# A change to a kernel

A Trainium2 kernel in Tile. Each change is traced through the code before it is run; then its result is given, and at the end why.

## The inputs

From the reference program:

~~~python
D_MODEL = 2048
BATCH = 1
SEQ = 256
DEPTH = 2
N_MIXERS = 3
HEAD_DIM = 64
ROPE_DIM = HEAD_DIM // 4
ROPE_THETA = 500000.0
NORM_EPS = 1e-5
A_HEADS = D_MODEL // HEAD_DIM
A_KV_HEADS = A_HEADS // 8
A_GROUP = A_HEADS // A_KV_HEADS
A_WIDTH = A_HEADS * HEAD_DIM
A_KV_WIDTH = A_KV_HEADS * HEAD_DIM
A_IN = 2 * A_WIDTH + 2 * A_KV_WIDTH
A_WINDOW = 128
A_QBLOCK = 128
B_HEADS = D_MODEL // HEAD_DIM
B_KV_GROUPS = 4
B_GROUP = B_HEADS // B_KV_GROUPS
B_WIDTH = B_HEADS * HEAD_DIM
B_KV_WIDTH = B_KV_GROUPS * HEAD_DIM
B_N_BRANCH = 3
B_IN = 2 * B_WIDTH + 6 * B_KV_WIDTH + B_N_BRANCH * B_HEADS
CMP_BLOCK = 32
CMP_STRIDE = 16
CMP_HIDDEN = 4 * HEAD_DIM
SLC_BLOCK = 64
SLC_TOPK = 16
B_WINDOW = 512
B_QBLOCK = 64
WIN_QBLOCK = 128
C_WIDTH = D_MODEL
C_IN = 4 * C_WIDTH
CONV_WIDTH = 3
N_A = (DEPTH + 2) // N_MIXERS
N_B = (DEPTH + 1) // N_MIXERS
N_C = DEPTH // N_MIXERS
kernel_name = "hybrid_swa_nsa_shortconv_trunk"
~~~

The reference program's inputs, by name, type and shape:

~~~text
x: float32 [1, 256, 2048]
positions: int32 [1, 256]
norm_w: float32 [2, 2048]
final_norm_w: float32 [2048]
a_w_in: float32 [1, 2048, 4608]
a_sinks: float32 [1, 32]
a_w_out: float32 [1, 2048, 2048]
b_w_in: float32 [1, 2048, 5728]
b_cmp_k_pos: float32 [1, 32, 64]
b_cmp_k_w1: float32 [1, 2048, 256]
b_cmp_k_w2: float32 [1, 256, 64]
b_cmp_v_pos: float32 [1, 32, 64]
b_cmp_v_w1: float32 [1, 2048, 256]
b_cmp_v_w2: float32 [1, 256, 64]
b_w_out: float32 [1, 2048, 2048]
c_w_in: float32 [0, 2048, 8192]
c_conv_w: float32 [0, 3, 2048]
c_w_out: float32 [0, 2048, 2048]
~~~

## The kernel

This version passes the check below. Parts that the changes do not touch are left out, as marked.

~~~python
import math
from collections import deque
from contextlib import ExitStack
import numpy as np
import concourse.bass as bass
import concourse.tile as tile
from concourse import mybir
from concourse._compat import with_exitstack
F32 = mybir.dt.float32
F32R = mybir.dt.float32r
I32 = mybir.dt.int32
AF = mybir.ActivationFunctionType
OP = mybir.AluOpType
AX = mybir.AxisListType
P = 128
D = 2048
KT = D // P
NT = 2
S = NT * P
NG = 4
HPG = 8
HD = 64
NB = 512
EPS = 1e-5
NEG = -3.0e38
FLOOR = -1.0e38
NC_CMP = 15
CH = 256
KEYS_B = 2 * S + 16
INV_FREQ = [1.0, 0.1939227432012558, 0.03760603070259094, 0.007292664609849453,
            0.0014142135623842478, 0.00027424818836152554, 5.3182957344688475e-05,
            1.0313385246263351e-05]
MAGIC = 12582912.0
TWO_PI = (6.28125, 0.0019350051879882812, 3.019916050561733e-07)
@with_exitstack
def trunk(ctx: ExitStack, tc: tile.TileContext, x, positions, norm_w, final_norm_w,
          a_w_in, a_sinks, a_w_out, b_w_in, kc_pos, kc_w1, kc_w2, vc_pos, vc_w1, vc_w2,
          b_w_out, consts, out):
    nc = tc.nc
    PE, ACT, DVE, POOL, SP = nc.tensor, nc.scalar, nc.vector, nc.gpsimd, nc.sync
    sb = ctx.enter_context(tc.tile_pool(name="sb", bufs=1))
    pp = ctx.enter_context(tc.tile_pool(name="pp", bufs=1, space=bass.MemoryType.PSUM))
    def acc_bank(name):
        return pp.tile([P, NB], F32, tag="acc", name=name, bufs=3)
    def s_bank(name):
        return pp.tile([P, NB], F32, tag="s", name=name, bufs=2)
    def t_bank(name, dt=F32):
        return pp.tile([P, 4, P], dt, tag="t", name=name, bufs=2)
    def dram(ap, off, pattern):
        return bass.AP(tensor=ap.tensor, offset=ap.offset + off, ap=pattern)
    def copy(out, in_, scale=1.0):
        ACT.activation(out, in_, AF.Copy, scale=scale)
    pos_i = sb.tile([P, NT], I32, name="pos_i")
    POOL.dma_start(pos_i, dram(positions, 0, [[1, P], [P, NT]]))
    cst = sb.tile([P, P + 8], F32, name="cst")
    SP.dma_start(cst, dram(consts, 0, [[CW, P], [1, P + 8]]))
    ident = cst[:, 0:P]
    xt = [sb.tile([P, D], F32, name=f"x{t}") for t in range(NT)]
    for h in range(2):
        for t in range(NT):
            SP.dma_start(xt[t][:, h * 1024:(h + 1) * 1024],
                         dram(x, t * P * D + h * 1024, [[D, P], [1, 1024]]))
        if h == 0:
            nw = sb.tile([32, 512], F32, tag="q32", name="nw", bufs=2)[:, 0:P]
            SP.dma_start(nw, dram(norm_w, 0, [[P, 32], [1, P]]))
    sinks = sb.tile([P, 32], F32, name="sinks")
    POOL.dma_start(sinks, dram(a_sinks, 0, [[0, P], [1, 32]]))
    identr = sb.tile([P, P], F32R, name="identr")
    DVE.tensor_copy(identr, ident)
    nhalf = sb.tile([P, 1], F32, name="nhalf")
    DVE.memset(nhalf, -0.5)
    posf = sb.tile([P, NT], F32, name="posf")
    DVE.tensor_copy(posf, pos_i)
    ang = sb.tile([P, NT, 8], F32, name="ang")
    for t in range(NT):
        DVE.tensor_scalar(ang[:, t], cst[:, P:P + 8], posf[:, t:t + 1], None, op0=OP.mult)
    red = sb.tile([P, 2, NT, 8], F32, name="red")
    rnd = sb.tile([P, 2, NT, 8], F32, name="rnd")
    for i, shift in enumerate((0.0, 0.25)):
        DVE.tensor_scalar(rnd[:, i], ang, 1.0 / (2.0 * math.pi), shift, op0=OP.mult, op1=OP.add)
        DVE.tensor_scalar(rnd[:, i], rnd[:, i], MAGIC, None, op0=OP.add)
        DVE.tensor_scalar(rnd[:, i], rnd[:, i], -MAGIC, None, op0=OP.add)
        src = ang
        for c in TWO_PI:
            DVE.scalar_tensor_tensor(red[:, i], rnd[:, i], -c, src, op0=OP.mult, op1=OP.add)
            src = red[:, i]
        if i:
            DVE.tensor_scalar(red[:, i], red[:, i], math.pi / 2, None, op0=OP.add)
    lim = float(np.nextafter(np.float32(math.pi), np.float32(0)))
    DVE.tensor_scalar(red, red, lim, -lim, op0=OP.min, op1=OP.max)
    cs = sb.tile([P, NT, 2, 8], F32, name="cs")
    sn = sb.tile([P, NT, 2, 8], F32, name="sn")
# ... lines 93 to 96 left out
    mask = sb.tile([P, 4, P], F32, name="mask")
    mask_c = sb.tile([P, NT, 16], F32, name="mask_c")
    for m in (mask, mask_c):
        POOL.memset(m, 0.0)
    for m in (mask[:, 0], mask[:, 2]):
        POOL.affine_select(out=m, in_=m, pattern=[[-1, P]], compare_op=OP.is_ge, fill=NEG,
                           base=0, channel_multiplier=1)
    POOL.affine_select(out=mask[:, 3], in_=mask[:, 3], pattern=[[1, P]], compare_op=OP.is_ge,
                       fill=NEG, base=-1, channel_multiplier=-1)
    for t in range(NT):
        POOL.affine_select(out=mask_c[:, t], in_=mask_c[:, t], pattern=[[-16, 16]],
                           compare_op=OP.is_ge, fill=NEG, base=P * t - 31, channel_multiplier=1)
    mflat = mask.rearrange("p a b -> p (a b)")
    nsink = sb.tile([P, 32], F32, name="nsink")
    DVE.tensor_scalar(nsink, sinks, -1.0, None, op0=OP.mult)
    gT = sb.tile([P, 32], F32, name="gT")
    tb = t_bank("nwT")
    PE.transpose(tb[:, 0, 0:32], nw, ident[0:32, 0:32])
    copy(gT, tb[:, 0, 0:32])
    urgent, queue = deque(), deque()
    state = {"credit": 0.0, "rate": 0.0}
    flags = set()
    def run_one():
        if urgent:
# ... lines 121 to 132 left out
    def background():
        state["credit"] = min(state["credit"] + state["rate"], 2 * state["rate"] + 200)
        while state["credit"] > 0:
            c = run_one()
            if c is None:
                state["credit"] = min(state["credit"], 0.0)
                return
            state["credit"] -= c
    def need(flag):
        while flag not in flags:
            c = run_one()
            assert c is not None, flag
    def new_hT():
        return (sb.tile([P, KT, S], F32R, tag="hT_hi", name="hT_hi"),
                sb.tile([P, KT, S], F32R, tag="hT_lo", name="hT_lo"))
    ssq = [sb.tile([P, NT, 4], F32, name=f"ssq{i}") for i in range(3)]
    rms = [sb.tile([P, NT], F32, name=f"r{i}") for i in range(3)]
    rq = [sb.tile([P, NT], F32, name=f"rq{i}") for i in range(2)]
    rh = [sb.tile([P, NT], F32, name=f"rh{i}") for i in range(2)]
    rbc = sb.tile([P, S], F32, name="rbc")
    def square(i, t, j):
        junk = sb.tile([P, NB], F32, tag="q32", name="junk", bufs=2)
        ACT.activation(junk, xt[t][:, j * NB:(j + 1) * NB], AF.Square, accum_out=ssq[i][:, t, j:j + 1])
    def rstd(i):
        ms = sb.tile([P, NT], F32, tag="ms", name="ms", bufs=2)
        DVE.tensor_reduce(ms, ssq[i], AX.X, OP.add)
        DVE.tensor_scalar(ms, ms, 1.0 / D, EPS, op0=OP.mult, op1=OP.add)
        POOL.tensor_tensor(out=rms[i], in0=ms, in1=nhalf.to_broadcast([P, NT]), op=OP.pow)
    def scales(i):
        rstd(i)
        DVE.tensor_scalar(rq[i], rms[i], HD ** -0.5, None, op0=OP.mult)
        DVE.tensor_scalar(rh[i], rms[i], 0.5, None, op0=OP.mult)
    def scale_rows(i):
        tb = t_bank("rbc")
        for t in range(NT):
            PE.transpose(tb[:, t, :], rh[i][:, t:t + 1].to_broadcast([P, P]), ident)
        copy(rbc, tb[:, 0:2, :].rearrange("p a b -> p (a b)"))
    def hT_col(i, hT, t, j):
        tb = t_bank("xT")
        for k in range(4):
            kt = 4 * j + k
            PE.transpose(tb[:, k, :], xt[t][:, kt * P:(kt + 1) * P], ident)
        for k in range(4):
            kt = 4 * j + k
            g = gT[:, i * KT + kt:i * KT + kt + 1]
            hi = hT[0][:, kt, t * P:(t + 1) * P]
            copy(hi, tb[:, k, :], scale=g)
            DVE.scalar_tensor_tensor(hT[1][:, kt, t * P:(t + 1) * P], tb[:, k, :], g, hi.bitcast(F32),
                                     op0=OP.mult, op1=OP.subtract)
    steps = []
    class Step:
        pass
    def load(st):
        raw = sb.tile([P, 1024], F32, tag="raw", name="raw", bufs=4)
        st.raw = raw
        st.dma(raw)
    def split(st):
        n = st.cols
        st.hi = sb.tile([P, 1024], F32R, tag="w_hi", name="w_hi", bufs=3)
        st.lo = sb.tile([P, 1024], F32R, tag="w_lo", name="w_lo", bufs=3)
        copy(st.hi[:, 0:n], st.raw[:, 0:n])
        DVE.tensor_sub(st.lo[:, 0:n], st.raw[:, 0:n], st.hi[:, 0:n])
    def w_dma(w, row0, nk, col0, ncol, width):
        def dma(raw):
            SP.dma_start(raw[:, 0:nk * ncol].rearrange("p (k n) -> p k n", k=nk),
                         dram(w, row0 * width + col0, [[width, P], [P * width, nk], [1, ncol]]))
        return dma
    def add_steps(w, width, col0, kind, act, post, before=None):
        blk = {}
        def mk(i):
            st = Step()
            st.cols = 1024
            st.dma = w_dma(w, i * 2 * P, 2, col0, NB, width)
            def half(b):
                if before:
                    before(i)
                hT = act()
                if i == 0:
                    blk[b] = acc_bank(f"acc{b}")
                ps = blk[b]
                for kk in range(2):
                    kt = 2 * i + kk
                    wh, wl = (w_[:, kk * NB:(kk + 1) * NB] for w_ in (st.hi, st.lo))
                    for pi, (ai, w_) in enumerate(((0, wh), (0, wl), (1, wh))):
                        first = kt == 0 and pi == 0
                        last = kt == KT - 1 and pi == 2
                        if kind == "tok":
                            PE.matmul(ps, hT[ai][:, kt, b * P:(b + 1) * P], w_, start=first, stop=last)
                        else:
                            for f in range(2):
                                fc = (2 * b + f) * P
                                PE.matmul(ps[:, f * S:(f + 1) * S], w_[:, fc:fc + P], hT[ai][:, kt, :],
                                          start=first and f == 0, stop=last, skip_group_check=True)
                if i == KT // 2 - 1:
                    post(b, ps)
            st.halves = [lambda: half(0), lambda: half(1)]
            return st
        for i in range(KT // 2):
            steps.append(mk(i))
    def rope(v, t, nh):
        tmp = sb.tile([P, 2, HPG, 16], F32, tag="rope", name="rope")
        a, b = tmp[:, 0, 0:nh, :], tmp[:, 1, 0:nh, :]
        def bc(tab, lo, n):
            return tab[:, t].rearrange("p a b -> p (a b)")[:, None, lo:lo + n].to_broadcast([P, nh, n])
        POOL.tensor_tensor(out=a, in0=v[:, :, 0:16], in1=bc(cs, 0, 16), op=OP.mult)
        POOL.tensor_tensor(out=b[:, :, 0:8], in0=v[:, :, 8:16], in1=bc(sn, 0, 8), op=OP.mult)
        POOL.tensor_tensor(out=b[:, :, 8:16], in0=v[:, :, 0:8], in1=bc(sn, 8, 8), op=OP.mult)
        POOL.tensor_tensor(out=v[:, :, 0:16], in0=a, in1=b, op=OP.add)
    qs = {}
    def post_q(layer, g):
        def post(t, ps):
            q32 = sb.tile([P, HPG, HD], F32, tag="q32", name="q32", bufs=2)
            copy(q32.rearrange("p h d -> p (h d)"), ps, scale=rq[layer][:, t:t + 1])
            rope(q32, t, HPG)
            s = sb.tile([P, HPG, 2, HD], F32R, tag="qs", name="qs", bufs=2)
            copy(s[:, :, 0, :], q32)
            DVE.tensor_sub(s[:, :, 1, :], q32, s[:, :, 0, :])
            qs[layer, g, t] = s
            flags.add(("q", layer, g, t))
        return post
    def q_transposed(layer, g, t):
        s = qs.pop((layer, g, t))
        qT = sb.tile([P, HPG, P], F32R, tag="qT", name="qT", bufs=2)
        for h in range(2):
            tb = t_bank("qT", F32R)
            for i in range(4):
                PE.transpose(tb[:, i, :], s[:, 4 * h + i].rearrange("p a d -> p (a d)"), identr)
            copy(qT[:, 4 * h:4 * h + 4, :], tb.bitcast(F32))
            yield 230.0
        return qT
    def key_stack(k32, n, name):
        s = sb.tile([P, 2, NG, 2, HD], F32R, tag="qs", name=name, bufs=2)
        src = k32[0:n, :, None, :].to_broadcast([n, NG, 2, HD])
        copy(s[0:n, 0], src)
        DVE.tensor_sub(s[0:n, 1], src, s[0:n, 0])
        return s
    def keys_to(kT, s, off):
        for hl in range(2):
            tb = t_bank("kT", F32R)
            for g in range(NG):
                PE.transpose(tb[:, g, :], s[:, hl, g].rearrange("p a d -> p (a d)"), identr)
            copy(kT[:, :, hl, off:off + P], tb.bitcast(F32))
            yield 230.0
    def post_kv(layer, kT, offs, vt):
        def post(t, ps):
            k32 = sb.tile([P, HPG, HD], F32, tag="q32", name="k32", bufs=2)[:, 0:NG]
            copy(k32.rearrange("p h d -> p (h d)"), ps[:, 0:256], scale=rms[layer][:, t:t + 1])
            DVE.tensor_scalar(vt()[:, t, :], ps[:, 256:512], rms[layer][:, t:t + 1], None, op0=OP.mult)
            rope(k32, t, NG)
            s = key_stack(k32, P, "kstack")
            urgent.append(keys_to(kT(), s, offs[t]))
        return post
    us = {}
    def post_z(layer, g):
        def post(b, ps):
            if b == 0:
                us[layer, g] = sb.tile([P, 4, S], F32, tag="u", name="u", bufs=2)
            u = us[layer, g][:, 2 * b:2 * b + 2, :]
            DVE.tensor_tensor(u, ps.rearrange("p (a b) -> p a b", a=2),
                              rbc[:, None, :].to_broadcast([P, 2, S]), op=OP.mult)
            th = sb.tile([P, 2, S], F32, tag="q32", name="th", bufs=2)
            ACT.activation(th, u, AF.Tanh)
            DVE.scalar_tensor_tensor(u, th, 1.0, u, op0=OP.add, op1=OP.mult)
            if b == 1:
                flags.add(("z", layer, g))
        return post
    def new_aT():
        return (sb.tile([P, KT, S], F32R, tag="aT_hi", name="aT_hi"),
                sb.tile([P, KT, S], F32R, tag="aT_lo", name="aT_lo"))
    def finalize(layer, g, t, pv, aT):
        while ("z", layer, g) not in flags:
            yield None
        u = us[layer, g][:, :, t * P:(t + 1) * P]
        DVE.tensor_tensor(u, u, pv, op=OP.mult)
        hi = aT[0][:, 4 * g:4 * g + 4, t * P:(t + 1) * P]
        copy(hi, u)
        DVE.tensor_sub(aT[1][:, 4 * g:4 * g + 4, t * P:(t + 1) * P], u, hi)
        flags.add(("a", layer, g, t))
        yield 0.0
    def evac(i, out, in_):
        if i % 2:
            DVE.tensor_copy(out, in_)
        else:
            copy(out, in_)
    def pt_tile():
        return sb.tile([P, 4, P], F32, tag="pt", name="pt", bufs=4)
    def pv_pair(pv, v, pts, first, last):
        for par in range(2):
            PE.matmul(pv[par * HD:(par + 1) * HD], v, pts[par], start=first, stop=last)
    def a_scores(g, t, kT, qT, par, sm, nm, den):
# ... lines 323 to 340 left out
        es = sb.tile([P, 4], F32, tag="es", name="es", bufs=2)
# ... lines 342 to 344 left out
        DVE.tensor_tensor(den, den, es, op=OP.add)
        DVE.reciprocal(den, den)
        POOL.tensor_tensor(out=sm[0][:, :, 0:n], in0=sm[0][:, :, 0:n],
                           in1=den[:, :, None].to_broadcast([P, 4, n]), op=OP.mult)
        yield 0.0
    def p_transposed(sms, br, off, k):
        pts = []
        for par in range(2):
            tb = t_bank("pT")
            for i in range(4):
                PE.transpose(tb[:, i, :], sms[par][br][:, i, off:off + P], ident)
            pt = pt_tile()
            evac(par + k, pt, tb)
            pts.append(pt)
            yield 440.0
        return pts
    def sm_tile():
        return sb.tile([P, 4, S], F32, tag="sm", name="sm", bufs=4)
    def pv_blocks(sms, blocks, pv, close):
        prev = None
        for k, (br, off, v) in enumerate(blocks):
            pts = yield from p_transposed(sms, br, off, k)
            if prev:
                pv_pair(pv, *prev, prev_first, False)
                yield 900.0
            prev, prev_first = (v, pts), k == 0
        pv_pair(pv, *prev, prev_first, close)
        yield 900.0
    def zip_pieces(a, b):
        live = [x_ for x_ in (a, b) if x_ is not None]
        while live:
            for x_ in list(live):
                try:
                    yield next(x_)
                except StopIteration:
                    live.remove(x_)
    def pv_bank():
        return pp.tile([P, 4, P], F32, tag="pv", name="pv", bufs=1)
    def a_front(g, t, kT, box):
        while ("q", 0, g, t) not in flags:
            yield None
        qT = yield from q_transposed(0, g, t)
        sms = []
        for par in range(2):
            sm = [sm_tile()]
            nm = sb.tile([P, 4], F32, tag="nm", name="nm", bufs=4)
            den = sb.tile([P, 4], F32, tag="den", name="den", bufs=4)
            yield from a_scores(g, t, kT, qT, par, sm, nm, den)
            sms.append(sm)
        box.append(sms)
    def a_back(g, t, vt, sms, aT):
        pv = pv_bank()
        gs = slice(g * HD, (g + 1) * HD)
        yield from pv_blocks(sms, [(0, i * P, vt[:, t - i, gs]) for i in range(t + 1)], pv, True)
        yield from finalize(0, g, t, pv, aT)
    def pipeline(units, front, back):
        prev = None
        for u in units + [None]:
            box = []
            fr = front(*u, box) if u else None
            bk = back(*prev[0], prev[1]) if prev else None
            yield from zip_pieces(fr, bk)
            prev = (u, box[0]) if u else None
    A_IN = a_w_in.shape[2]
    hT0 = new_hT()
    kTA = sb.tile([P, NG, 2, KEYS_B], F32R, tag="kT", name="kTA")
    vA = sb.tile([P, NT, NG * HD], F32, tag="va", name="vA")
    aTA = new_aT()
    def first_block(i):
        if i not in first_done:
            first_done.add(i)
            j = i // 2 + 1
            if j < 4:
                hT_col(0, hT0, i % 2, j)
            for t, jj in {0: [(0, 0), (0, 1)], 1: [(1, 0), (1, 1)], 2: [(0, 2), (0, 3)], 3: [(1, 2), (1, 3)]}.get(i, []):
                square(0, t, jj)
            if i == 4:
                scales(0)
            if i == 5:
                scale_rows(0)
    first_done = set()
    add_steps(a_w_in[0], A_IN, 2048, "tok", lambda: hT0,
              post_kv(0, lambda: kTA, (P, 0), lambda: vA), before=first_block)
    for g in range(NG):
        add_steps(a_w_in[0], A_IN, g * NB, "tok", lambda: hT0, post_q(0, g))
        add_steps(a_w_in[0], A_IN, 2560 + g * NB, "feat", lambda: hT0, post_z(0, g))
    nA = len(steps)
    hT1 = []
    def out_before(layer):
        def before(i):
            for t in range(NT):
                need(("a", layer, i // 2, t))
        return before
    def hT_gen(j):
        for t in range(NT):
            hT_col(1, hT1[0], t, j)
            yield 440.0
        flags.add(("hT", j))
        if j == 3:
            scales(1)
            yield 0.0
            scale_rows(1)
            yield 220.0
    def post_out_a(j):
        def post(t, ps):
            cols = slice(j * NB, (j + 1) * NB)
            DVE.tensor_tensor(xt[t][:, cols], ps, xt[t][:, cols], op=OP.add)
            square(1, t, j)
            if t == NT - 1:
                if not hT1:
                    hT1.append(new_hT())
                urgent.append(hT_gen(j))
        return post
    for j in range(4):
        add_steps(a_w_out[0], D, j * NB, "tok", lambda: aTA, post_out_a(j),
                  before=out_before(0) if j == 0 else None)
    nA_out = len(steps)
    B_IN = b_w_in.shape[2]
    hT_b = lambda: hT1[0]
    lay = {}
    def b_tiles():
        lay["kT"] = sb.tile([P, NG, 2, KEYS_B], F32R, tag="kT", name="kTB")
        lay["vs"] = sb.tile([P, NT, NG * HD], F32, tag="va", name="vs")
        lay["vw"] = sb.tile([P, NT, NG * HD], F32, tag="vw", name="vw")
        lay["kc"] = [room(NG * P).rearrange("p (g u) -> p g u", g=NG) for _ in range(2)]
        lay["vbd"] = sb.tile([P, NG, P], F32R, tag="vbd", name="vbd")
        lay["gate"] = sb.tile([P, NT, 3, 32], F32, tag="gate", name="gate")
        DVE.memset(lay["kT"][:, :, :, 271:272].bitcast(F32), 0.0)
        DVE.memset(lay["vbd"].bitcast(F32), 0.0)
    def kc_gen(t, s):
        for kind in range(2):
            tb = t_bank("kcT")
            for g in range(NG):
                PE.transpose(tb[:, g, :], s[:, kind * NG + g].rearrange("p a d -> p (a d)"), ident)
            for par in range(2):
                rows = slice(par * HD, (par + 1) * HD)
                evac(par, lay["kc"][kind][rows, :, t * HD:(t + 1) * HD], tb[rows, :, par::2])
            yield 440.0
        if t == NT - 1:
            for kind in range(2):
                yield from mlp_inputs(kind)
    def post_kc(t, ps):
        if t == 0:
            b_tiles()
        s = sb.tile([P, 2 * NG, 2, HD], F32, tag="qs", name="kcdup", bufs=2)
        DVE.tensor_scalar(s, ps.rearrange("p (a d) -> p a d", d=HD)[:, :, None, :].to_broadcast([P, 2 * NG, 2, HD]),
                          rms[1][:, t:t + 1], None, op0=OP.mult)
        urgent.append(kc_gen(t, s))
    mlp = {}
    POS = {0: kc_pos, 1: vc_pos}
    W1 = {0: kc_w1, 1: vc_w1}
    W2 = {0: kc_w2, 1: vc_w2}
    def room(n, rows=P):
        o = mlp["used"]
        mlp["used"] += n
        return mlp["room"][0:rows, o:o + n]
    def mlp_loads():
        mlp["X"] = sb.tile([P, KT * S], F32R, tag="aT_hi", name="X")
        mlp["room"] = sb.tile([P, KT * S], F32, tag="aT_lo", name="room")
        mlp["used"] = 0
        for kind in range(2):
            mlp["pos", kind] = room(P, KT)
            POOL.dma_start(mlp["pos", kind], dram(POS[kind], 0, [[P, KT], [1, P]]))
            mlp["w2", kind] = room(2 * HD).rearrange("p (a d) -> p a d", a=2)
            POOL.dma_start(mlp["w2", kind], dram(W2[kind], 0, [[HD, P], [P * HD, 2], [1, HD]]))
        mlp["fold"] = room(60, 122)
        POOL.dma_start(mlp["fold"], dram(consts, P + 8, [[CW, 122], [1, 60]]))
        mlp["sel"] = room(NG * HD, 60).rearrange("p (a d) -> p a d", a=NG)
        POOL.dma_start(mlp["sel"], dram(consts, P + 68, [[CW, 60], [HD, NG], [1, HD]]))
    def mlp_inputs(kind):
        tb = t_bank("posT")
        PE.transpose(tb[:, 0, 0:KT], mlp["pos", kind], ident[0:KT, 0:KT])
        X = mlp["X"][:, kind * 2048:kind * 2048 + KT * 122].rearrange("p (k m) -> p k m", k=KT)
        posT = tb[:, 0, 0:KT]
        copy(X[:, :, 60], posT)
        DVE.tensor_sub(X[:, :, 121], posT, X[:, :, 60])
        kcT = lay["kc"][kind]
        for g in range(NG):
            base = kcT[:, g, :]
            src = bass.AP(tensor=base.tensor, offset=base.offset, ap=[base.ap[0], [1, KT], [8, NC_CMP]])
            hi = X[:, :, g * NC_CMP:(g + 1) * NC_CMP]
            copy(hi, src)
            DVE.tensor_sub(X[:, :, 61 + g * NC_CMP:61 + (g + 1) * NC_CMP], src, hi)
            if g % 2:
                yield 60.0
        mlp["X", kind] = X
        flags.add(("X", kind))
        yield 0.0
    def mlp_tail(kind, ps):
        H = room(CH)
        copy(H[0:122], ps[0:122, 0:CH])
        yield 0.0
        tb = t_bank("hid")
        for ut in range(2):
            PE.matmul(tb[:, ut, 0:60], H[0:122, ut * P:(ut + 1) * P], mlp["fold"], start=True, stop=True)
        xg, x3 = (room(120).rearrange("p (a b) -> p a b", a=2) for _ in range(2))
        copy(xg, tb[:, 0:2, 0:60])
        DVE.tensor_tensor(x3, xg, xg, op=OP.mult)
        DVE.tensor_scalar(x3, x3, 0.044715, 1.0, op0=OP.mult, op1=OP.add)
        DVE.tensor_tensor(x3, x3, xg, op=OP.mult)
        ACT.activation(x3, x3, AF.Tanh, scale=math.sqrt(2.0 / math.pi))
        DVE.tensor_scalar(xg, xg, 0.5, None, op0=OP.mult)
        DVE.scalar_tensor_tensor(xg, x3, 1.0, xg, op0=OP.add, op1=OP.mult)
        yield 220.0
        yield 0.0
        tb = t_bank("cmp")
        for ut in range(2):
            PE.matmul(tb[0:60, 0, 0:HD], xg[:, ut, :], mlp["w2", kind][:, ut, :], start=ut == 0, stop=ut == 1)
        c32 = room(HD, 60)
        copy(c32, tb[0:60, 0, 0:HD])
        yield 220.0
        if kind == 0:
            s = sb.tile([P, 1024], F32R, tag="qs", name="cstack", bufs=2)[0:60, 0:256].rearrange(
                "p (a b d) -> p a b d", a=2, b=2)
            src = c32[:, None, :].to_broadcast([60, 2, HD])
            copy(s[:, 0], src)
            DVE.tensor_sub(s[:, 1], src, s[:, 0])
            yield 0.0
            tb = t_bank("ckT", F32R)
            for hl in range(2):
                PE.transpose(tb[:, hl, 0:60], s[:, hl].rearrange("p a d -> p (a d)"), identr[0:60, 0:60])
            for hl in range(2):
                copy(lay["kT"][:, :, hl, 256:271],
                     tb[:, hl, 0:60].bitcast(F32).rearrange("p (g c) -> p g c", g=NG))
            yield 110.0
            flags.add("kcmp")
        else:
            yield 0.0
            tb = t_bank("vsel")
            for g in range(NG):
                for b in range(2):
                    PE.matmul(tb[b * HD:(b + 1) * HD, g, 0:HD], mlp["sel"][:, g, :], c32, start=True, stop=True)
            vh = sb.tile([P, 1024], F32R, tag="qs", name="vh", bufs=2)[:, 0:256].rearrange("p (g d) -> p g d", g=NG)
            copy(vh, tb[:, :, 0:HD])
            for b in range(2):
                for hl in range(2):
                    rows = slice(b * HD + hl * 32, b * HD + hl * 32 + 32)
                    o = lay["vbd"][rows, :, b * HD:(b + 1) * HD]
                    if hl == 0:
                        copy(o, vh[rows].bitcast(F32))
                    else:
                        DVE.tensor_sub(o, tb[rows, :, 0:HD], vh[rows])
            yield 900.0
            flags.add("vcmp")
    def add_mlp(kind):
        box = {}
        def mk(i):
            st = Step()
            st.cols = 1024
            st.dma = w_dma(W1[kind][0], i * 4 * P, 4, 0, CH, CH)
            def half(b):
                if i == 0 and b == 0:
                    need(("X", kind))
                    box["ps"] = acc_bank("mlp")
                X = mlp["X", kind]
                ps = box["ps"]
                for kk in (2 * b, 2 * b + 1):
                    kt = 4 * i + kk
                    for pi, w_ in enumerate((st.hi, st.lo)):
                        PE.matmul(ps[0:122, 0:CH], X[:, kt, :], w_[:, kk * CH:(kk + 1) * CH],
                                  start=kt == 0 and pi == 0, stop=kt == KT - 1 and pi == 1)
                if i == 3 and b == 1:
                    urgent.append(mlp_tail(kind, ps))
            st.halves = [lambda: half(0), lambda: half(1)]
            return st
        for i in range(4):
            steps.append(mk(i))
    def gate_gen(g32):
        tb = t_bank("gate")
        for t in range(NT):
            PE.transpose(tb[:, t, 0:96], g32[:, t * P:(t + 1) * P], ident[0:96, 0:96])
        for t in range(NT):
            o = lay["gate"][:, t].rearrange("p a b -> p (a b)")
            ACT.activation(o, tb[:, t, 0:96], AF.Tanh, scale=rh[1][:, t:t + 1])
        DVE.tensor_scalar(lay["gate"], lay["gate"], 0.5, 0.5, op0=OP.mult, op1=OP.add)
        flags.add("gate")
        yield 220.0
    def add_gates():
        box = {}
# ... lines 624 to 627 left out
            def half(b):
                if i == 0 and b == 0:
                    box["ps"] = acc_bank("gates")
                ps, hT = box["ps"], hT_b()
                for kk in range(4 * b, 4 * b + 4):
                    kt = 8 * i + kk
                    wh, wl = (w_[:, kk * 96:(kk + 1) * 96] for w_ in (st.hi, st.lo))
                    for pi, (ai, w_) in enumerate(((0, wh), (0, wl), (1, wh))):
                        PE.matmul(ps[0:96, 0:S], w_, hT[ai][:, kt, :], start=kt == 0 and pi == 0,
                                  stop=kt == KT - 1 and pi == 2)
                if i == 1 and b == 1:
                    g32 = room(S, 96)
                    copy(g32, ps[0:96, 0:S])
                    urgent.append(gate_gen(g32))
# ... lines 642 to 645 left out
    def b_before(i):
        if i % 2 == 0:
            need(("hT", i // 2))
    def b_add(col, kind, post, before=None):
        add_steps(b_w_in[0], B_IN, col, kind, hT_b, post, before=before)
    aTB = []
# ... lines 652 to 699 left out
    def cmp_softmax(g, t, sc):
        mx = sb.tile([P, HPG], F32, tag="mx", name="mx")
        DVE.tensor_reduce(mx, sc, AX.X, OP.max)
        DVE.tensor_scalar(mx, mx, FLOOR, None, op0=OP.max)
# ... lines 704 to 709 left out
        POOL.tensor_tensor(out=sc, in0=sc, in1=mx[:, :, None].to_broadcast([P, HPG, 16]), op=OP.mult)
        pc = sb.tile([P, HPG, 2, 2, 16], F32R, tag="pc", name="pc")
        src = sc[:, :, None, :].to_broadcast([P, HPG, 2, 16])
# ... lines 713 to 715 left out
    def b_front(g, t, box):
        while ("q", 1, g, t) not in flags or "kcmp" not in flags or "gate" not in flags:
            yield None
        qT = yield from q_transposed(1, g, t)
        sms = []
        sc = sb.tile([P, HPG, 16], F32, tag="sc", name="sc", bufs=2)
        for par in range(2):
            sm = [sm_tile() for _ in range(2)]
            nm = sb.tile([P, 2, 4], F32, tag="nmb", name="nmb", bufs=4)
            den = sb.tile([P, 2, 4], F32, tag="denb", name="denb", bufs=4)
            yield from b_scores(g, t, qT, par, sm, nm, den, sc)
            sms.append(sm)
        pc = cmp_softmax(g, t, sc)
        yield 0.0
        box.append((sms, pc))
    def b_back(g, t, ctx_):
        sms, pc = ctx_
        if not aTB:
            aTB.append(new_aT())
        while "vcmp" not in flags:
            yield None
        gs = slice(g * HD, (g + 1) * HD)
        vs, vw = lay["vs"], lay["vw"]
        if t == 0:
            blocks = [(0, 0, vs[:, 0, gs]), (1, 0, vw[:, 0, gs])]
        else:
            blocks = [(0, 0, vs[:, 1, gs]), (0, P, vs[:, 0, gs]), (1, 0, vw[:, 0, gs]), (1, P, vw[:, 1, gs])]
        pv = pv_bank()
        yield from pv_blocks(sms, blocks, pv, False)
        tb = t_bank("pcT", F32R)
        for i in range(4):
            PE.transpose(tb[:, i, :], pc[:, 2 * i:2 * i + 2].rearrange("p a b c d -> p (a b c d)"), identr)
        pcT = sb.tile([P, 4, P], F32R, tag="pt", name="pcT", bufs=4)
        copy(pcT, tb.bitcast(F32))
        yield 230.0
        yield 0.0
        PE.matmul(pv.rearrange("p a b -> p (a b)"), lay["vbd"][:, g, :], pcT.rearrange("p a b -> p (a b)"),
                  start=False, stop=True)
        yield 220.0
        yield from finalize(1, g, t, pv, aTB[0])
    gf = {}
    def post_out_b(j):
        def post(t, ps):
            cols = slice(j * NB, (j + 1) * NB)
            if not gf:
                gf["t"] = sb.tile([P, KT * S], F32, tag="hT_hi", name="gf")[:, 0:D]
                POOL.dma_start(gf["t"], dram(final_norm_w, 0, [[0, P], [1, D]]))
            DVE.tensor_tensor(xt[t][:, cols], ps, xt[t][:, cols], op=OP.add)
            square(2, t, j)
            POOL.tensor_tensor(out=xt[t][:, cols], in0=xt[t][:, cols], in1=gf["t"][:, cols], op=OP.mult)
        return post
    for j in range(4):
        add_steps(b_w_out[0], D, j * NB, "tok", lambda: aTB[0], post_out_b(j),
                  before=out_before(1) if j == 0 else None)
    units = [(g, t) for g in range(NG) for t in range(NT)]
    queue.append(pipeline(units, lambda g, t, box: a_front(g, t, kTA, box),
                          lambda g, t, sms: a_back(g, t, vA, sms, aTA)))
    n = len(steps)
    AHEAD, LOADS = 2, 4
    for i, st in enumerate(steps):
        st.idx = i
    for i in range(min(LOADS, n)):
        load(steps[i])
    for t in range(NT):
        hT_col(0, hT0, t, 0)
    for i in range(AHEAD):
        split(steps[i])
    rates = [(0, 450.0), (nA, 900.0), (nA + 8, 600.0), (nA_out, 700.0), (nB, 1200.0)]
    for i, st in enumerate(steps):
        for start, r in rates:
            if i == start:
                state["rate"] = r
        if i == nA_out:
            mlp_loads()
        if i == nA + 8:
            queue.append(pipeline(units, b_front, b_back))
        if i + LOADS < n:
            load(steps[i + LOADS])
        if i + AHEAD < n:
            split(steps[i + AHEAD])
        for h in st.halves:
            h()
            background()
    rstd(2)
    for h in range(2):
        for t in range(NT):
            v = xt[t][:, h * 1024:(h + 1) * 1024]
            if t == 0:
                DVE.tensor_scalar(v, v, rms[2][:, t:t + 1], None, op0=OP.mult)
            else:
                copy(v, v, scale=rms[2][:, t:t + 1])
            SP.dma_start(dram(out, t * P * D + h * 1024, [[D, P], [1, 1024]]), v)
CW = P + 8 + 60 + NG * HD
def _consts():
    c = np.zeros((P, CW), np.float32)
    c[:, 0:P] = np.eye(P, dtype=np.float32)
    c[:, P:P + 8] = np.asarray(INV_FREQ, np.float32)
    fold = c[:, P + 8:P + 68]
    for m in range(60):
        fold[m, m] = 1.0
        fold[61 + m, m] = 1.0
    fold[60, :] = 1.0
    fold[121, :] = 1.0
    sel = c[:, P + 68:].reshape(P, NG, 4, 16)
    for g in range(NG):
        for j in range(NC_CMP):
            sel[g * NC_CMP + j, g, :, j] = 1.0
    return c
_INS = ["x", "positions", "norm_w", "final_norm_w", "a_w_in", "a_sinks", "a_w_out", "b_w_in",
        "b_cmp_k_pos", "b_cmp_k_w1", "b_cmp_k_w2", "b_cmp_v_pos", "b_cmp_v_w1", "b_cmp_v_w2", "b_w_out"]
def kernel(**inputs):
    import concourse.bacc as _bacc
    from concourse.bass_utils import run_bass_kernel_spmd as _run
    nc = _bacc.Bacc("TRN2", target_bir_lowering=False, num_devices=1)
    arrays, args = {}, []
    data = {name: np.ascontiguousarray(inputs[name]) for name in _INS}
    data["consts"] = _consts()
    for name, a in data.items():
        arrays[f"in_{name}"] = a
        args.append(nc.dram_tensor(f"in_{name}", a.shape, mybir.dt.from_np(a.dtype), kind="ExternalInput").ap())
    args.append(nc.dram_tensor("out_0", (1, S, D), F32, kind="ExternalOutput").ap())
    with tile.TileContext(nc) as tc:
        trunk(tc, *args)
    r = _run(nc, [arrays], core_ids=[0])
    return r.results[0]["out_0"]
~~~

## The check

Each version is built for the chip and then run in the instruction-level simulator with its race detector on. The run must end, and the outputs must be finite and agree with the reference within bounds. A version can fail by a data race, a semaphore race, a deadlock, NaN or inf, wrong values, a read of memory that it has not written, or a refusal by the build. The simulator fills memory that was never written with NaN and refuses most reads of bytes that still belong to an earlier tile. Tile gives a tile its slot at its first write; tiles of one tag take their slots in the order in which the code first writes them, while other ready work may be reordered; a deadlock over slots is found when the kernel is built.

## Change 1, to the kernel above

~~~diff
--- before.py
+++ after.py
@@ -1,3 +1,4 @@
+import heapq
 import math
 from collections import deque
 from contextlib import ExitStack
@@ -23,6 +24,7 @@
 NB = 512
 EPS = 1e-5
 NEG = -3.0e38
+FIRST, LAST = 1 << 20, -(1 << 20)
 FLOOR = -1.0e38
 NC_CMP = 15
 CH = 256
@@ -32,14 +34,232 @@
             1.0313385246263351e-05]
 MAGIC = 12582912.0
 TWO_PI = (6.28125, 0.0019350051879882812, 3.019916050561733e-07)
+def _sliced_shape(shape, idx):
+    idx = idx if isinstance(idx, tuple) else (idx,)
+    out, box, d = [], [], 0
+    for i in idx:
+        if i is None:
+            out.append(1)
+            continue
+        n = shape[d]
+        d += 1
+        if isinstance(i, slice):
+            r = range(*i.indices(n))
+            out.append(len(r))
+            box.append((r[0], r[-1] + 1))
+        else:
+            box.append((i, i + 1))
+    return tuple(out) + tuple(shape[d:]), tuple(box)
+def _rearranged_shape(shape, pattern, kw):
+    def parse(side):
+        groups, cur = [], None
+        for tok in side.replace("(", " ( ").replace(")", " ) ").split():
+            if tok == "(":
+                cur = []
+            elif tok == ")":
+                groups.append(cur)
+                cur = None
+            elif cur is None:
+                groups.append([tok])
+            else:
+                cur.append(tok)
+        return groups
+    lhs, rhs = (parse(s) for s in pattern.split("->"))
+    size = dict(kw)
+    for group, n in zip(lhs, shape):
+        free = [a for a in group if a not in size]
+        known = math.prod(size[a] for a in group if a in size)
+        for a in free:
+            size[a] = n // known
+    return tuple(math.prod(size[a] for a in g) for g in rhs)
+class View:
+    def __init__(self, base, steps, shape, dtype, box):
+        self.base, self.steps, self.shape, self.dtype, self.box = base, steps, tuple(shape), dtype, box
+    def _with(self, step, shape=None, dtype=None, box=None):
+        return View(self.base, self.steps + (step,), shape or self.shape, dtype or self.dtype, box or self.box)
+    def __getitem__(self, idx):
+        shape, box = _sliced_shape(self.shape, idx)
+        return self._with(lambda a: a[idx], shape, box=None if self.steps else box)
+    def rearrange(self, pattern, **kw):
+        return self._with(lambda a: a.rearrange(pattern, **kw), _rearranged_shape(self.shape, pattern, kw))
+    def bitcast(self, dt):
+        return self._with(lambda a: a.bitcast(dt), dtype=dt)
+    def to_broadcast(self, shape):
+        return self._with(lambda a: a.to_broadcast(shape), shape)
+    def strides(self, ap):
+        return self._with(lambda a: bass.AP(tensor=a.tensor, offset=a.offset, ap=[a.ap[0]] + ap),
+                          (self.shape[0],) + tuple(n for _, n in ap))
+    def resolve(self):
+        a = self.base.real()
+        for step in self.steps:
+            a = step(a)
+        return a
+class Tile(View):
+    def __init__(self, plan, pool, shape, dtype, tag, name, bufs, psum):
+        super().__init__(self, (), shape, dtype, None)
+        self.pool, self.tag, self.name, self.bufs, self.psum = pool, tag, name, bufs, psum
+        self.accesses, self.tile = [], None
+        ring = plan.rings.setdefault((id(pool), tag), [])
+        self.before = ring[-1] if ring else None
+        self.old = ring[-bufs] if len(ring) >= bufs else None
+        ring.append(self)
+    def real(self):
+        if self.tile is None:
+            if self.before is not None:
+                self.before.real()
+            self.tile = self.pool.tile(list(self.shape), self.dtype, tag=self.tag, name=self.name, bufs=self.bufs)
+        return self.tile
+class Ring:
+    def __init__(self, plan, pool, psum=False):
+        self.plan, self.pool, self.psum = plan, pool, psum
+    def tile(self, shape, dtype, name, tag=None, bufs=1):
+        return Tile(self.plan, self.pool, shape, dtype, tag or name, name, bufs, self.psum)
+class Engine:
+    def __init__(self, plan, name, real):
+        self.plan, self.name, self.real = plan, name, real
+    def __getattr__(self, method):
+        return lambda *args, **kw: self.plan.record(self, method, args, kw)
+class Op:
+    pass
+def _overlap(a, b):
+    return a is None or b is None or all(x[0] < y[1] and y[0] < x[1] for x, y in zip(a, b))
+def _price(eng, method, args, kw, out, ins):
+    n = math.prod(out.shape[1:]) if out is not None else 0
+    if eng == "PE":
+        lhs = args[1] if len(args) > 1 else kw["lhsT"]
+        r = lhs.dtype == F32R
+        if method == "transpose":
+            return (out.shape[-1] * (1 if r else 2) / 2.4 + 2, 0)
+        if r:
+            return (max(n, 256) / 2.4 + 2, 0)
+        return (n * (4 if out.shape[0] > 64 else 2) / 2.4 + 2, 0)
+    if method == "dma_start":
+        return (1050 if eng == "POOL" else 60, 2200)
+    ptrs = sum(isinstance(kw.get(k), View) for k in ("scale", "bias", "scalar", "scalar1"))
+    ptrs += sum(isinstance(a, View) and math.prod(a.shape[1:]) == 1 and n > 2 for a in args[1:])
+    psum = any(v.base.psum for v in ins)
+    if eng == "ACT":
+        return (0.833 * n + (51 if psum else 93) + 93 * ptrs + (93 if "accum_out" in kw else 0), 0)
+    if eng == "DVE":
+        fast = method in ("tensor_copy", "tensor_scalar") and not psum
+        m = max(n, *(math.prod(v.shape[1:]) for v in ins)) if ins else n / 2
+        return ((0.52 if fast else 1.042) * m + 69 + 61 * ptrs + 10, 0)
+    return (1.667 * n + 185 + (300 if kw.get("op") == OP.pow else 0), 0)
+class Plan:
+    LATENCY = {"PE": 220, "ACT": 150, "DVE": 150, "POOL": 150, "SP": 0}
+    SLACK = {"PE": 400, "ACT": 0, "DVE": 0, "POOL": 0, "SP": 0}
+    BYTES_NS = 350.0
+    def __init__(self):
+        self.rings, self.ops, self.early = {}, [], 0
+    def record(self, eng, method, args, kw):
+        operands = list(enumerate(args)) + list(kw.items())
+        outs = [a for n, a in operands if isinstance(a, View) and n in (0, "out", "accum_out")]
+        ins = [a for n, a in operands if isinstance(a, View) and n not in (0, "out", "accum_out")]
+        op = Op()
+        op.i, op.eng, op.early = len(self.ops), eng.name, self.early
+        op.deps, op.order = set(), set()
+        def emit():
+            def real(a):
+                return a.resolve() if isinstance(a, View) else a
+            return getattr(eng.real, method)(*[real(a) for a in args], **{k: real(a) for k, a in kw.items()})
+        op.emit = emit
+        for vs, writes in ((ins, False), (outs, True)):
+            for v in vs:
+                b = v.base
+                if not b.accesses:
+                    if b.old is not None:
+                        op.deps.update(a[0] for a in b.old.accesses)
+                    if b.before is not None and b.before.accesses:
+                        op.order.add(b.before.accesses[0][0])
+                for j, box, wrote, who in b.accesses:
+                    if ((writes or wrote) and _overlap(v.box, box)) or (b.psum and who != eng.name):
+                        op.deps.add(j)
+        for vs, writes in ((ins, False), (outs, True)):
+            for v in vs:
+                v.base.accesses.append((op.i, v.box, writes, eng.name))
+        op.deps.discard(op.i)
+        op.order.discard(op.i)
+        big = [v for v in outs if v is not kw.get("accum_out")]
+        op.cost, op.tail = _price(eng.name, method, args, kw, big[0] if big else None, ins)
+        op.bytes = 0
+        if method == "dma_start":
+            v = (outs + ins)[0]
+            op.bytes = 4 * math.prod(v.shape)
+        self.ops.append(op)
+        return op
+    def order(self):
+        ops = self.ops
+        users = [[] for _ in ops]
+        left = [0] * len(ops)
+        ready = [0.0] * len(ops)
+        for op in ops:
+            left[op.i] = len(op.deps) + len(op.order)
+            for d in op.deps:
+                users[d].append((op.i, True))
+            for d in op.order:
+                users[d].append((op.i, False))
+        free = dict.fromkeys(self.LATENCY, 0.0)
+        waiting = {e: [] for e in free}
+        able = {e: [] for e in free}
+        events, dma_free = [0.0], 0.0
+        for op in ops:
+            if not left[op.i]:
+                heapq.heappush(waiting[op.eng], (0.0, op.i))
+        started = []
+        while events:
+            t = heapq.heappop(events)
+            moved = True
+            while moved:
+                moved = False
+                for e in free:
+                    if free[e] > t:
+                        continue
+                    while waiting[e] and waiting[e][0][0] <= t:
+                        i = heapq.heappop(waiting[e])[1]
+                        heapq.heappush(able[e], (i - ops[i].early, i))
+                    if not able[e]:
+                        if waiting[e]:
+                            heapq.heappush(events, waiting[e][0][0])
+                        continue
+                    i = heapq.heappop(able[e])[1]
+                    op = ops[i]
+                    op.start = t
+                    end = t + op.cost
+                    free[e] = end
+                    if op.bytes:
+                        dma_free = max(dma_free, end + 700) + op.bytes / self.BYTES_NS
+                        end = dma_free + 1500
+                    heapq.heappush(events, free[e])
+                    started.append((t, i))
+                    moved = True
+                    for u, data in users[i]:
+                        o = ops[u]
+                        at = t
+                        if data:
+                            at = end + (0 if o.eng == op.eng and not op.bytes
+                                        else self.LATENCY[op.eng] + self.SLACK[o.eng])
+                        ready[u] = max(ready[u], at)
+                        left[u] -= 1
+                        if not left[u]:
+                            heapq.heappush(waiting[o.eng], (ready[u], u))
+                            heapq.heappush(events, max(t, ready[u]))
+        assert len(started) == len(ops)
+        self.length = max(op.start + op.cost for op in ops)
+        return [ops[i] for _, i in started]
+    def emit(self):
+        for op in self.order():
+            op.emit()
 @with_exitstack
 def trunk(ctx: ExitStack, tc: tile.TileContext, x, positions, norm_w, final_norm_w,
           a_w_in, a_sinks, a_w_out, b_w_in, kc_pos, kc_w1, kc_w2, vc_pos, vc_w1, vc_w2,
           b_w_out, consts, out):
     nc = tc.nc
-    PE, ACT, DVE, POOL, SP = nc.tensor, nc.scalar, nc.vector, nc.gpsimd, nc.sync
-    sb = ctx.enter_context(tc.tile_pool(name="sb", bufs=1))
-    pp = ctx.enter_context(tc.tile_pool(name="pp", bufs=1, space=bass.MemoryType.PSUM))
+    plan = Plan()
+    PE, ACT, DVE, POOL, SP = (Engine(plan, n, e) for n, e in (
+        ("PE", nc.tensor), ("ACT", nc.scalar), ("DVE", nc.vector), ("POOL", nc.gpsimd), ("SP", nc.sync)))
+    sb = Ring(plan, ctx.enter_context(tc.tile_pool(name="sb", bufs=1)))
+    pp = Ring(plan, ctx.enter_context(tc.tile_pool(name="pp", bufs=1, space=bass.MemoryType.PSUM)), psum=True)
+    ctx.enter_context(tc.manual_schedule())
     def acc_bank(name):
         return pp.tile([P, NB], F32, tag="acc", name=name, bufs=3)
     def s_bank(name):
@@ -188,10 +408,12 @@
         st.dma(raw)
     def split(st):
         n = st.cols
+        plan.early = FIRST
         st.hi = sb.tile([P, 1024], F32R, tag="w_hi", name="w_hi", bufs=3)
         st.lo = sb.tile([P, 1024], F32R, tag="w_lo", name="w_lo", bufs=3)
         copy(st.hi[:, 0:n], st.raw[:, 0:n])
         DVE.tensor_sub(st.lo[:, 0:n], st.raw[:, 0:n], st.hi[:, 0:n])
+        plan.early = 0
     def w_dma(w, row0, nk, col0, ncol, width):
         def dma(raw):
             SP.dma_start(raw[:, 0:nk * ncol].rearrange("p (k n) -> p k n", k=nk),
@@ -217,12 +439,16 @@
                         first = kt == 0 and pi == 0
                         last = kt == KT - 1 and pi == 2
                         if kind == "tok":
+                            plan.early = LAST
                             PE.matmul(ps, hT[ai][:, kt, b * P:(b + 1) * P], w_, start=first, stop=last)
+                            plan.early = 0
                         else:
+                            plan.early = LAST
                             for f in range(2):
                                 fc = (2 * b + f) * P
                                 PE.matmul(ps[:, f * S:(f + 1) * S], w_[:, fc:fc + P], hT[ai][:, kt, :],
                                           start=first and f == 0, stop=last, skip_group_check=True)
+                            plan.early = 0
                 if i == KT // 2 - 1:
                     post(b, ps)
             st.halves = [lambda: half(0), lambda: half(1)]
@@ -520,8 +746,7 @@
         DVE.tensor_sub(X[:, :, 121], posT, X[:, :, 60])
         kcT = lay["kc"][kind]
         for g in range(NG):
-            base = kcT[:, g, :]
-            src = bass.AP(tensor=base.tensor, offset=base.offset, ap=[base.ap[0], [1, KT], [8, NC_CMP]])
+            src = kcT[:, g, :].strides([[1, KT], [8, NC_CMP]])
             hi = X[:, :, g * NC_CMP:(g + 1) * NC_CMP]
             copy(hi, src)
             DVE.tensor_sub(X[:, :, 61 + g * NC_CMP:61 + (g + 1) * NC_CMP], src, hi)
@@ -805,6 +1030,7 @@
             else:
                 copy(v, v, scale=rms[2][:, t:t + 1])
             SP.dma_start(dram(out, t * P * D + h * 1024, [[D, P], [1, 1024]]), v)
+    plan.emit()
 CW = P + 8 + 60 + NG * HD
 def _consts():
     c = np.zeros((P, CW), np.float32)
~~~

### Trace

1. The hunks, in order.
 - `import heapq`, and `FIRST, LAST = 1 << 20, -(1 << 20)`: host-side names.
 - `_sliced_shape`, `_rearranged_shape`, `View`, `Tile`, `Ring`: symbolic tiles that carry shape, dtype and an index box; the real `pool.tile` call moves to emission. All SBUF and PSUM tags are touched.
 - `Engine`, `Op`, `_price`, `Plan`: every engine call is recorded, given dependences, list-scheduled by a cost model and emitted in that new order.
 - In `trunk`: engines and pools are wrapped, and `tc.manual_schedule()` is entered.
 - `split`: its two ops get priority `FIRST`. `add_steps`: its matmuls get priority `LAST`.
 - `mlp_inputs`: the hand-built AP becomes `.strides([[1, KT], [8, NC_CMP]])`.
 - `plan.emit()` closes `trunk`.

2. Shapes. `room(NG * P).rearrange("p (g u) -> p g u", g=NG)` gives size g=4 and u=512//4=128, so (128,4,128). `k32[0:n, :, None, :]` gives (128,4,1,64), then the broadcast (128,4,2,64). `tb[rows, :, par::2]` has range 1,3,...,127 for par=1 and box (1,128). For `strides`, the largest offset is 15+8*14=127, inside the 128 elements of u. The AP is built from the same tensor, offset and first dimension as before. This part closes.

3. Boxes. `box=None if self.steps else box` takes a box only from an index on the bare tile. `_with` keeps `self.box` when given None. So `k32[:, 0:NG]`, sliced again, keeps the wider first box, which is conservative. A rearrange before any index leaves None, which `_overlap` treats as touching everything. Ordinary RAW, WAR and WAW inside one tile are therefore covered.

4. Operands. Outputs are found at position 0 or under `out` and `accum_out`; everything else counts as an input. A matmul with start=False also reads its output, but it is a write against overlapping writes, so it is ordered. `accum_out=ssq[i][:, t, j:j+1]` is recorded as a write, and `scale=g` as a read. A store to `out` has its SBUF view as an input, so it waits for the scaling op. Data flow through a single tile closes here.

5. Rotation of slots. Does every access to a new tile stand behind the old tile's users? The lines are
 `if not b.accesses:`
 ` if b.old is not None: op.deps.update(a[0] for a in b.old.accesses)`
 ` if b.before is not None and b.before.accesses: op.order.add(...)`
 Only the first recorded access receives these edges. Later accesses receive an edge only through
 `((writes or wrote) and _overlap(v.box, box)) or (b.psum and who != eng.name)`.

6. Applied to `hT_col`: four `PE.transpose(tb[:, k, :], ...)`. For k=0 the box is ((0,128),(0,1),(0,128)); for k=1 it is ((0,128),(1,2),(0,128)). In the middle dimension 0<2 holds but 1<1 does not, so there is no overlap. Both ops have `who` equal to PE, so the PSUM clause is false. k=1, 2 and 3 thus have no edge to k=0, to `b.old` or to `b.before`; they wait only for `xt` and `ident`. Does the scheduler keep PE ops in recorded order anyway? `heapq.heappush(able[e], (i - ops[i].early, i))` ranks only ops that are already ready, so a blocked k=0 is overtaken.

7. First trips on tag "t", `bufs=2`. The printed creations are nwT, xT for t=0 (call it X0) and xT for t=1 (X1). For X1, `ring[-2]` is nwT, so X1 k=0 waits for nwT's transpose and its copy to `gT`. X0 has no `old`; X0 k=0 has an order edge to nwT's transpose. X0 k=1..3 and X1 k=1..3 have neither.

8. Times in the model. SP records cst, x0 first half, x1 first half, then nw, since `if h == 0` follows the inner t loop. Each x half is 128*1024*4 = 524288 bytes, 1498 ns at 350. nw is 32*128*4 = 16384 bytes, 47 ns. Let T be the end of x1's first half. x0's first half ends at T-1498, nw at T+47. PE consumers become ready 400 later (SP latency 0, slack 400).
 - T-1098: X0 k=1, 2, 3 run, about 109 ns each, done near T-772. X0 k=0 stays blocked on nwT.
 - T+400: X1 k=1 is ready and PE is idle, so it starts and holds PE to about T+509.
 - T+447: nwT's transpose becomes ready and starts at T+509.
 The emitted PE sequence therefore begins X0 k1, k2, k3, X1 k1, nwT.

9. What do those emissions do to the slots? `real()` calls `self.before.real()`, so the `tile()` calls run in ring order, but a slot is taken at first write. X0 takes one slot, X1 the other, and nwT comes third with two slots. It needs X0 or X1 released. Release of X0 needs its evacuations, `copy(hi, tb[:, k, :], scale=g)`, where `g` comes from `gT`. `gT` is written by `copy(gT, tb[:, 0, 0:32])`, which reads nwT. The chain is nwT waits for X0 or X1, which wait for `gT`, which waits for nwT: a cycle.

10. Would slots handed out in `tile()` order save it? Then X1 would own nwT's slot and its k=1 write would have to wait for nwT's copy. That write stands before nwT's transpose on PE, and `manual_schedule` was entered so that the planned order holds. PE would wait on work queued behind itself: again a cycle.

11. Is step 8 a fragile accident? The same gap stands at every multi-transpose bank: `p_transposed` fills four disjoint boxes of one "t" bank, and i=1..3 carry no edge to the previous user of that bank. Whenever evacuation lags, they overtake i=0. The prologue is merely the first place, and the model is deterministic.

12. Remaining places. For tag "hT_hi", later writes of hT1 follow `xt` sums that need `aTA`, which needs hT0 matmuls including z for g=3; that one is likely closed. The `LAST` matmuls on "acc" overlap within a bank, so they stay chained. a_scores, b_scores, cmp_softmax, add_gates, run_one and part of mlp_tail are left out; nothing here rests on them.

13. Weighing. Views, shapes and in-tile dependences hold. The slot edges attach only to the first recorded access, and the planned order writes X0 and X1 before nwT. That is met in the prologue, before any value could be wrong, and both readings of slot assignment end in a cycle. The forecast is a deadlock over the "t" slots, most likely found at build; a refusal to read reassigned bytes is the lesser alternative.

Verdict before the run: it deadlocks (chance of passing: 7 in 100).

### Result

The version deadlocked.

~~~text
DeadlockException: Deadlock detected!
Tile xT_146 (needed by I-154, InstMatmult from kernel.py::164) is waiting for a slot of tag 't' of pool 'pp' (bufs=2); all of that tag's slots are held by xT_138, xT_147.
Tile raw_222 (needed by I-223, InstDMACopy from kernel.py::164) is waiting for a slot of tag 'raw' (without tag= or offset=, a tile's tag is its name) of pool 'sb' (bufs=4); all of that tag's slots are held by raw_79, raw_81, raw_83, raw_85.
If the tiles on a line above must be live at the same time, raise bufs= for their tag or give some of them another tag.
  line 1063, in kernel: with tile.TileContext(nc) as tc:
~~~

## Trying a fix

Steps 5 and 6 found this: only the first recorded access carries slot edges. The message's three `xT` names fit `hT_col(0, hT0, 0, 1)`, whose later transposes also read x0's first half: `xT_147` overtook `xT_146`, while `xT_138` awaits `gT`. `raw_222` waits behind the same stall.

~~~diff
--- before.py
+++ after.py
@@ -172,4 +172,6 @@
                     if b.before is not None and b.before.accesses:
                         op.order.add(b.before.accesses[0][0])
+                else:
+                    op.order.add(b.accesses[-1 if b.psum else 0][0])
                 for j, box, wrote, who in b.accesses:
                     if ((writes or wrote) and _overlap(v.box, box)) or (b.psum and who != eng.name):
~~~

Each later access now follows its tile's first access, which already carries the `old` and `before` edges. In PSUM every access follows the preceding one, so a `start=True` matmul cannot slip into another group of its bank. All edges point to earlier records, so the plan has no cycle. The main remaining risk is an old tile used after its successor's first record, perhaps in `qs`; the left-out score code could hide another fault. Chance of passing: 73 in 100.

The patched version passed the check.

The run confirms that tying later accesses to the first closes the slot cycle; the patched version was not run on a chip. The patch cures the fault but adds more order than this cycle needs. Index 0 would give every access the slot edges; -1 also keeps one engine's disjoint transposes, matmuls and reads of one PSUM bank in recorded order, giving up that freedom. Whether the score code needs the stricter order cannot be judged, because its lines are left out. The risk named for `qs` did not show.

## Why change 1 failed

The deciding rule comes from the page's account of slots and from the message: a tile takes its slot at its first write, and the write emitted first need not be the one recorded first. A planner that fixes the order can prevent this by giving every access that could become a tile's first write the slot edges, either directly or by placing it behind the op that carries them.

Before the change Tile's own ordering kept the first writes of a tag in code order, so these transposes could not overtake an earlier bank's claim.

On a chip. The build stops while the instructions are being ordered, so no program exists and nothing reaches a chip.

The trace in hindsight. Steps 5 and 6 decided it, and they hold.

Step 7 lists only nwT, X0 and X1 as "The printed creations"; `first_block(0)` creates another bank next (X2).

Step 8, "X0 k1, k2, k3, X1 k1, nwT", is false: X2 k=1 to 3 become ready at T-1098 too and finish near T-446, before X1 at T+400.

Step 9, "X1 the other, and nwT comes third", is false: X2 takes the other slot and X1 is the one refused.

Step 12, "The `LAST` matmuls on "acc" overlap within a bank", is false for `feat`: columns 0 to 256 and 256 to 512 are disjoint. The same step counts part of `mlp_tail` among the left-out lines, which is false: that function is printed whole. Step 13's "in-tile dependences hold" fails for `feat` too: the first f=1 matmul has no edge to the f=0 matmul whose `start` clears the bank's written-bits in the quadrants it writes.

The result shows that slots do not follow `tile()` order, so step 10's alternative does not arise, and it rules out step 13's lesser alternative. The patched version also orders the later transposes that step 11 saw in `p_transposed` and the f=1 matmul.

To carry over. When a kernel replaces Tile's ordering with its own list scheduler, check that every access to a tile, not just the first recorded one, carries the tile's slot edges or follows an access that carries them. Follow disjoint sub-writes of a bank, including banks created by later steps whose inputs arrive earlier.
